# A change to a kernel

A Trainium2 kernel in Tile for eight cores. Each change is traced through the code before it is run; then its result is given, and at the end why.

## The inputs

From the reference program:

~~~python
D_MODEL = 2048
BATCH = 1
SEQ = 256
DEPTH = 1
CHUNK = 64
D_MIX = D_MODEL
D_ATTN = D_MIX // 2
D_POOL = D_MIX - D_ATTN
HEAD_DIM = 128
N_HEADS = D_ATTN // HEAD_DIM
POOL_WINDOWS = (2, 4, 8, 16)
N_POOL_GROUPS = len(POOL_WINDOWS)
POOL_GROUP_DIM = D_POOL // N_POOL_GROUPS
D_FF = ((8 * D_MODEL // 3 + 127) // 128) * 128
Q_BLOCK = 128
N_MOD = 9
D_IN_PROJ = 3 * D_ATTN + N_HEADS + D_POOL
EPS = 1e-6
kernel_name = "hybrid_fox_pool_macaron_block"
_drawn_inputs = setup_float32
def setup_float32(seed: int = 0) -> dict:
    key = jax.random.key(0)
    ks = jax.random.split(key, 20)
    L = DEPTH
    return {
        "x": _nrm(ks[0], (BATCH, SEQ, D_MODEL), 1.0),
        "c": _nrm(ks[1], (BATCH, D_MODEL), 1.0),
        "w_ada": _nrm(ks[2], (L, D_MODEL, N_MOD * D_MODEL), 0.5 * D_MODEL ** -0.5),
        "b_ada": _nrm(ks[3], (L, N_MOD * D_MODEL), 0.02),
        "ffn1_norm_g": 1.0 + _nrm(ks[4], (L, D_MODEL), 0.05),
        "ffn1_w_in": _nrm(ks[5], (L, D_MODEL, 2 * D_FF), D_MODEL ** -0.5),
        "ffn1_w_out": _nrm(ks[6], (L, D_FF, D_MODEL), D_FF ** -0.5),
        "mix_norm_g": 1.0 + _nrm(ks[7], (L, D_MODEL), 0.05),
        "w_in": _nrm(ks[8], (L, D_MODEL, D_IN_PROJ), D_MODEL ** -0.5),
        "b_forget": jax.random.uniform(ks[9], (L, N_HEADS), jnp.float32, 1.0, 4.0),
        "q_norm_g": 1.0 + _nrm(ks[10], (L, HEAD_DIM), 0.05),
        "k_norm_g": 1.0 + _nrm(ks[11], (L, HEAD_DIM), 0.05),
        "pool_w": _nrm(ks[12], (L, N_POOL_GROUPS, POOL_GROUP_DIM, POOL_GROUP_DIM), POOL_GROUP_DIM ** -0.5),
        "pool_scale": 1.0 + _nrm(ks[13], (L, D_POOL), 0.1),
        "w_out": _nrm(ks[14], (L, D_MIX, D_MODEL), D_MIX ** -0.5),
        "ffn2_norm_g": 1.0 + _nrm(ks[15], (L, D_MODEL), 0.05),
        "ffn2_w_in": _nrm(ks[16], (L, D_MODEL, 2 * D_FF), D_MODEL ** -0.5),
        "ffn2_w_out": _nrm(ks[17], (L, D_FF, D_MODEL), D_FF ** -0.5),
        "final_norm_g": 1.0 + _nrm(ks[18], (D_MODEL,), 0.05),
    }
def setup_float32(seed=0):
    import zlib
    import numpy as np
    out = dict(_drawn_inputs(seed))
    spreads = {}
    factors = {'b_ada': 2.884,
     'ffn1_norm_g': 7.48,
     'mix_norm_g': 5.109,
     'q_norm_g': 8.0,
     'k_norm_g': 8.0,
     'pool_scale': 2.864,
     'ffn2_norm_g': 7.303}
    for name, (base, spread) in spreads.items():
        noise = np.random.default_rng([zlib.crc32(name.encode()), seed]).standard_normal(out[name].shape)
        drawn = base * np.exp(spread * noise) if base else spread * noise
        out[name] = __import__('jax').numpy.asarray(drawn.astype(out[name].dtype))
    for name, factor in factors.items():
        out[name] = (out[name] * factor).astype(out[name].dtype)
    return out
def setup_inputs():
    return {k: jnp.asarray(v).astype(jnp.bfloat16) for k, v in setup_float32(0).items()}
~~~

## The kernel

This version passes the check below.

~~~python
import concourse.bass as bass
from concourse import mybir
BF = mybir.dt.bfloat16
F32 = mybir.dt.float32
I32 = mybir.dt.int32
AF = mybir.ActivationFunctionType
ALU = mybir.AluOpType
AX = mybir.AxisListType
GROUPS = [list(range(8))]
FF = 688
EPS = 1e-6
NEG = -1.0e30
KT = [(0, 128), (128, 128), (256, 128), (384, 128), (512, 128), (640, 48)]
CB = [(0, 256), (256, 256), (512, 176)]
AG_GROUPS = [[0, 1], [2], [3, 4], [5], [6, 7], [8]]
def input_shard_spec():
    a = ("core_a", "core_b", "hbm")
    return {
        "c": (None, a),
        "w_ada": (None, a, None),
        "ffn1_w_out": (None, a, None),
        "ffn2_w_out": (None, a, None),
        "b_forget": (None, a),
    }
def kernel(tc, ins, outs):
    nc = tc.nc
    out = outs[0]
    V, A, T, P = nc.vector, nc.scalar, nc.tensor, nc.gpsimd
    pid = nc.sync.partition_id()
    grp = pid // 2
    vgrp = nc.vector.partition_id() // 2
    def mm(o, l, r, start, stop):
        return T.matmul(o, l, r, start=start, stop=stop)
    with tc.sbuf_pool(name="const", bufs=1) as cp, tc.sbuf_pool(
        name="wts", bufs=1
    ) as wp, tc.sbuf_pool(name="act", bufs=1) as ap_, tc.psum_pool(
        name="ps", bufs=1
    ) as pp:
        def bank(i, shape=(128, 512), dt=F32, name="bk"):
            return pp.tile(list(shape), dt, name=f"{name}{i}", tag=f"b{i}", bufs=1)
        gath = [
            cp.tile([36, len(g), 512], BF, name=f"gath{i}")
            for i, g in enumerate(AG_GROUPS)
        ]
        rs = [cp.tile([128, 2048], BF, name=f"rs{h}") for h in range(2)]
        hz = [cp.tile([128, 128, 16], BF, name=f"hz{h}") for h in range(2)]
        ofull = [hz[h][:].rearrange("p t k -> p (t k)").rearrange("p (r f) -> p r f", r=8) for h in range(2)]
        shared = [t[:] for t in gath + rs + hz]
        coll = tc.collective(replica_groups=GROUPS, shared_outs=shared, sems=26)
        cc = coll.__enter__()
        nsem = [0]
        def send(dst, src, acquire=None, **pat):
            sem = cc.sems[nsem[0]]
            nsem[0] += 1
            inc = cc.remote_dma_broadcast_einops(dst, src, remote_sem=sem, **pat)
            cc.wait_inc(sem, inc, acquire=[acquire if acquire is not None else dst])
        man = tc.manual_schedule()
        man.__enter__()
        wdmas = []
        def wdma(o, i, depth=4):
            d = nc.sync.dma_start(out=o, in_=i)
            if len(wdmas) >= depth:
                tc.add_manual_dep(
                    d.ins,
                    wdmas[-depth].ins.name,
                    mybir.DependencyInfo(
                        mybir.DependencyClass.Sync, mybir.DependencyReason.DATA
                    ),
                    reason="queue depth",
                )
            wdmas.append(d)
            return d
        xin, zns = [], []
        def load_x(h):
            t = wp.tile([128, 2048], BF, name=f"x{h}", tag="wo", bufs=6)
            zns.append(wp.tile([128, 2048], BF, name=f"zn{h}", tag="wo", bufs=6))
            nc.sync.dma_start(out=t[:], in_=ins["x"][0, h * 128 : h * 128 + 128, :])
            xin.append(t)
        ada_src = ins["w_ada"][0].rearrange("(k p) n -> p k n", p=128)
        ada_w = {}
        def load_ada(c):
            t = wp.tile([128, 2, 2048], BF, name="ada", bufs=3)
            for q in range(2):
                wdma(
                    t[:, :, q * 1024 : q * 1024 + 1024],
                    ada_src[:, :, c * 2048 + q * 1024 : c * 2048 + q * 1024 + 1024],
                )
            ada_w[c] = t
        def load_win(name):
            src = ins[name][0].rearrange("(k p) (two n) -> p k two n", p=128, two=2)
            ts = []
            for k in range(16):
                t = wp.tile([128, 2, FF], BF, name="win", bufs=16)
                wdma(t[:], src[:, k, :, bass.ds(pid * FF, FF)])
                ts.append(t)
            return ts
        def load_wo(name):
            src = ins[name][0]
            ts = []
            for o, n in KT:
                t = wp.tile([128, 2048], BF, name="wo", bufs=6)
                wdma(t[0:n, :], src[o : o + n, :])
                ts.append(t)
            return ts
        cv = cp.tile([2, 128], BF, name="cv")
        A.dma_start(out=cv[:], in_=ins["c"][0, :].rearrange("(k p) -> k p", p=128))
        load_x(0)
        load_ada(0)
        load_ada(1)
        vecs = cp.tile([52, 128], BF, name="vecs")
        for i, n in enumerate(["ffn1_norm_g", "mix_norm_g", "ffn2_norm_g"]):
            A.dma_start(
                out=vecs[i * 16 : i * 16 + 16, :],
                in_=ins[n][0, :].rearrange("(k p) -> k p", p=128),
            )
        A.dma_start(out=vecs[48:49, :], in_=ins["q_norm_g"][0:1, :])
        A.dma_start(out=vecs[49:50, :], in_=ins["k_norm_g"][0:1, :])
        nc.sync.dma_start(
            out=vecs[50:51, :], in_=ins["pool_scale"][0:1, bass.ds(pid * 128, 128)]
        )
        nc.sync.dma_start(
            out=vecs[51:52, :], in_=ins["pool_scale"][0:1, bass.ds(pid * 128, 128)]
        )
        bsrc = ins["b_ada"][0, :].rearrange("(c a f) -> a c f", c=9, a=4)
        A.dma_start(out=gath[0][32:36, :, :], in_=bsrc[:, 0:2, :])
        load_x(1)
        xo = cp.tile([32, 2048], BF, name="xo")
        for h in range(2):
            nc.sync.dma_start(
                out=xo[h * 16 : h * 16 + 16, :],
                in_=ins["x"][0, bass.ds(pid * 16 + h * 128, 16), :],
            )
        win1 = load_win("ffn1_w_in")
        for i, g in list(enumerate(AG_GROUPS))[1:]:
            nc.sync.dma_start(out=gath[i][32:36, :, :], in_=bsrc[:, g[0] : g[-1] + 1, :])
        bfg = cp.tile([128, 1], BF, name="bfg")
        nc.sync.dma_start(out=bfg[:], in_=ins["b_forget"][0:1, 0:1].to_broadcast([128, 1]))
        gfin = cp.tile([128, 256], BF, name="gfin")
        for b in range(8):
            nc.sync.dma_start(
                out=gfin[b * 16 : b * 16 + 16, :],
                in_=ins["final_norm_g"][b * 256 : b * 256 + 256]
                .unsqueeze(0)
                .to_broadcast([16, 256]),
            )
        vi = cp.tile([128, 128], F32, name="vi")
        P.iota(vi[:], [[1, 128]], base=0, channel_multiplier=-1, allow_small_or_imprecise_dtypes=True)
        ri = cp.tile([36, 1], I32, name="ri")
        P.iota(ri[:], [[0, 1]], base=0, channel_multiplier=1)
        fi = cp.tile([128, 128], F32, name="fi")
        P.iota(fi[:], [[1, 128]], base=1, channel_multiplier=0, allow_small_or_imprecise_dtypes=True)
        vm = cp.tile([128, 128], I32, name="vm")
        P.iota(vm[:], [[1, 128]], base=128, channel_multiplier=-1)
        bi = cp.tile([128, 128], F32, name="bi")
        P.iota(bi[:], [[1, 8], [0, 16]], base=0, channel_multiplier=0, allow_small_or_imprecise_dtypes=True)
        ident = cp.tile([128, 128], BF, name="ident")
        V.tensor_scalar(ident[:], vi[:], 0.0, None, op0=ALU.is_equal)
        rif = cp.tile([36, 1], F32, name="rif")
        V.tensor_scalar(ri[:], ri[:], 3, None, op0=ALU.bitwise_and)
        V.tensor_copy(rif[:], ri[:])
        sel4 = cp.tile([36, 4], BF, name="sel4")
        V.tensor_scalar(sel4[:], fi[0:36, 0:4], -1.0, rif[:, 0:1], op0=ALU.add, op1=ALU.is_equal)
        epsb = cp.tile([128, 1], F32, name="epsb")
        V.memset(epsb[:], EPS)
        def rsqrt_v(dst, src, n, scale):
            w = ap_.tile([128, 2, n], F32, name=f"rsq{n}", bufs=2)
            m, t, y = w[:, 0, :], w[:, 1, :], dst
            V.tensor_scalar(m, src, -0.5 * scale, -0.5 * EPS, op0=ALU.mult, op1=ALU.add)
            V.tensor_scalar(
                y.bitcast(I32), m.bitcast(I32), -0.5, 519526879.0, op0=ALU.mult, op1=ALU.add
            )
            for _ in range(3):
                V.tensor_mul(t, y, y)
                V.tensor_mul(t, t, m)
                V.scalar_tensor_tensor(y, t, 1.5, y, op0=ALU.add, op1=ALU.mult)
        def rsqrt_a(dst, src, scale):
            A.activation(dst, src, AF.Ln, scale=scale, bias=epsb[:, 0:1])
            A.activation(dst, dst, AF.Exp, scale=-0.5)
        pc = bank(5, (128, 2), BF, "pc")
        T.transpose(pc[:], cv[:], ident[0:2, 0:2])
        cact = cp.tile([128, 2], F32, name="cact")
        A.activation(cact[:], pc[:], AF.Silu)
        cb = cp.tile([128, 2, 32], BF, name="cb")
        V.tensor_copy(cb[:], cact[:].unsqueeze(2).to_broadcast([128, 2, 32]))
        zT = []
        def prep_x(h, banks):
            ss = ap_.tile([128, 4], F32, name="ssx", bufs=2)
            zn = zns[h]
            x = xin[h]
            A.activation(zn[:, 0:1024], x[:, 0:1024], AF.Square, accum_out=ss[:, 0:1])
            V.scalar_tensor_tensor(
                zn[:, 1024:2048], x[:, 1024:2048], 1.0, x[:, 1024:2048],
                op0=ALU.mult, op1=ALU.mult, accum_out=ss[:, 1:2],
            )
            V.tensor_add(ss[:, 2:3], ss[:, 0:1], ss[:, 1:2])
            rsqrt_v(ss[:, 3:4], ss[:, 2:3], 1, 1.0 / 2048)
            for g, b in enumerate(banks):
                V.tensor_scalar(
                    zn[:, g * 1024 : g * 1024 + 1024], x[:, g * 1024 : g * 1024 + 1024],
                    ss[:, 3:4], None, op0=ALU.mult,
                )
                t = bank(b, (128, 8, 128), BF, "zT")
                for k in range(8):
                    T.transpose(t[:, k, :], zn[:, g * 1024 + k * 128 : g * 1024 + k * 128 + 128], ident[:])
                zT.append(t)
        prep_x(0, (6, 7))
        parts = {}
        chunk_of = {c: (i, j) for i, g in enumerate(AG_GROUPS) for j, c in enumerate(g)}
        def ada_mm(c, b):
            i, j = chunk_of[c]
            if j == 0:
                parts[i] = cp.tile([128, 2, 512], BF, name="part", bufs=2)
            pa = bank(b, name="pa")
            for k in range(2):
                for a in range(4):
                    T.matmul(
                        pa[32 * a : 32 * a + 32, :],
                        cb[:, k, :],
                        ada_w[c][:, k, a * 512 : a * 512 + 512],
                        start=k == 0,
                        stop=k == 1,
                        tile_position=(0, 32 * a),
                    )
            A.activation(parts[i][:, j, :], pa[:], AF.Copy)
            if j == len(AG_GROUPS[i]) - 1:
                send(
                    gath[i][0:32, :, :].rearrange("p c f -> p (c f)"),
                    parts[i][0:128:32, 0 : j + 1, :].rearrange("p c f -> p (c f)"),
                    acquire=gath[i][0:32, :, :],
                    repeat="R a f -> S (R a) f",
                )
        ada_mm(0, 0)
        ada_mm(1, 1)
        pv = bank(5, (128, 52), BF, "pv")
        T.transpose(pv[:], vecs[:], ident[0:52, 0:52])
        gcol = cp.tile([128, 52], F32, name="gcol")
        V.tensor_copy(gcol[:], pv[:])
        prep_x(1, (3, 4))
        modc = cp.tile([128, 9, 16], F32, name="modc")
        def mods(i, b):
            g = AG_GROUPS[i]
            pm = bank(b, (128, 2, 16), F32, "pm")
            for j, c in enumerate(g):
                for q in range(4):
                    mm(pm[:, j, q:16:4], gath[i][:, j, q * 128 : q * 128 + 128], sel4[:], True, True)
                if c % 3 == 0:
                    V.tensor_copy(modc[:, c, :], pm[:, j, :])
                elif c % 3 == 1:
                    s = c // 3
                    V.scalar_tensor_tensor(
                        modc[:, c, :], pm[:, j, :], 1.0, gcol[:, s * 16 : s * 16 + 16],
                        op0=ALU.add, op1=ALU.mult,
                    )
                else:
                    V.tensor_scalar(modc[:, c, :], pm[:, j, :], 1.0 if c == 5 else 0.5, None, op0=ALU.mult)
        mods(0, 2)
        h1 = wp.tile([128, 2, 16, 128], BF, tag="wu", name="h1", bufs=1)
        for h in range(2):
            for k in range(16):
                src = zT[h * 2 + k // 8][:, k % 8, :]
                if k % 2 == 0:
                    V.tensor_scalar(
                        h1[:, h, k, :], src, modc[:, 1, k : k + 1], modc[:, 0, k : k + 1],
                        op0=ALU.mult, op1=ALU.add,
                    )
                else:
                    A.activation(
                        h1[:, h, k, :], src, AF.Identity,
                        scale=modc[:, 1, k : k + 1], bias=modc[:, 0, k : k + 1],
                    )
        wo1 = load_wo("ffn1_w_out")
        load_ada(2)
        x32 = cp.tile([128, 2, 16, 16], F32, name="x32")
        def own_x(b):
            px = bank(b, (128, 16, 32), BF, "px")
            for k in range(16):
                T.transpose(px[:, k, :], xo[:, k * 128 : k * 128 + 128], ident[0:32, 0:32])
            V.tensor_copy(x32[:], px[:].rearrange("p k (h t) -> p h t k", h=2))
        def ffn_in(pw, lhs, w, k):
            for (o, n), p in zip(CB, pw):
                mm(p[:, 0 : 2 * n], lhs(k), w[k][:, :, o : o + n], k == 0, k == 15)
        def ffn_act(pw):
            a = ap_.tile([128, FF], BF, name="actv", bufs=2)
            for (o, n), p in zip(CB, pw):
                s = ap_.tile([128, 256], F32, name="silu", bufs=2)
                A.activation(s[:, 0:n], p[:, 0:n], AF.Silu)
                V.tensor_mul(a[:, o : o + n], s[:, 0:n], p[:, n : 2 * n])
            return a
        def ffn_T(a, b):
            pt = bank(b, (128, 6, 128), BF, "pt")
            aT = ap_.tile([128, 6, 128], BF, name="actT", bufs=2)
            for i, (o, n) in enumerate(KT):
                T.transpose(pt[0:n, i, :], a[:, o : o + n], ident[:])
                if i == 1:
                    A.activation(aT[:, 0:2, :], pt[:, 0:2, :], AF.Copy)
                if i == 3:
                    V.tensor_copy(aT[:, 2:4, :], pt[:, 2:4, :])
            A.activation(aT[:, 4, :], pt[:, 4, :], AF.Copy)
            V.tensor_copy(aT[0:48, 5, :], pt[0:48, 5, :])
            return aT
        def evac(y, j, p):
            o = y[:, j * 512 : j * 512 + 512]
            if j % 2:
                V.tensor_copy(o, p)
            else:
                A.activation(o, p, AF.Copy)
        def y_tile():
            return ap_.tile([128, 2048], BF, name="y", bufs=2)
        def rs_send(h, y, i):
            c = slice(i * 1024, i * 1024 + 1024)
            send(rs[h][:, c], y[:, c], rearrange="R (S t) f -> S (R t) f", sizes={"t": 16})
        sel16 = cp.tile([128, 16], BF, name="sel16")
        ones = cp.tile([128, 128], F32, name="ones")
        def chain1(h, s, bk):
            V_ = V
            t = ap_.tile([128, 16, 16], F32, name="t3", bufs=2)
            q = ap_.tile([128, 16, 16], F32, name="sq", bufs=2)
            r = ap_.tile([128, 16], F32, name="red", bufs=2)
            ps = bk[:, 0:256].rearrange("p (t k) -> p t k", k=16)
            for k in range(16):
                mm(ps[:, :, k], rs[h][:, k * 128 : k * 128 + 128], sel16[:], True, True)
            V_.tensor_mul(t[:], ps, modc[:, 3 * s + 2, :].unsqueeze(1).to_broadcast([128, 16, 16]))
            V_.tensor_add(x32[:, h], x32[:, h], t[:])
            V_.tensor_mul(q[:], x32[:, h], x32[:, h])
            V_.tensor_reduce(r[:], q[:], axis=AX.X, op=ALU.add)
            return r
        def chain2(h, s, bk, r):
            mm(bk[:, 256:272], ones[:], r[:], True, True)
            rr = ap_.tile([128, 16], F32, name="rr", bufs=2)
            rsqrt_a(rr[:], bk[:, 256:272], 1.0 / 2048)
            return rr
        def chain3(h, s, rr):
            xs = ap_.tile([128, 16, 16], F32, name="xs", bufs=2)
            hl = ap_.tile([128, 16, 16], BF, name="hl", bufs=2)
            bc = lambda c: modc[:, c, :].unsqueeze(1).to_broadcast([128, 16, 16])
            V.tensor_mul(xs[:], x32[:, h], bc(3 * s + 1))
            V.tensor_mul(xs[:], xs[:], rr[:].unsqueeze(2).to_broadcast([128, 16, 16]))
            V.tensor_add(hl[:], xs[:], bc(3 * s))
            send(
                hz[h][:].rearrange("p t k -> p (t k)").rearrange("p (r f) -> p r f", r=8),
                hl[:].rearrange("p t k -> p (t k)"),
                acquire=hz[h][:],
                repeat="R p f -> S p R f",
            )
        lh1 = [lambda k, h=h: h1[:, h, k, :] for h in range(2)]
        lhh = [lambda k, h=h: hz[h][:, :, k] for h in range(2)]
        wA = [bank(i, name="w") for i in (0, 1, 2)]
        wB = None
        kb = 0
        for k in range(16):
            ffn_in(wA, lh1[0], win1, k)
            if k >= 6 and k % 3 != 2:
                if wB is None:
                    wB = [bank(i, name="w") for i in (3, 4, 5)]
                ffn_in(wB, lh1[1], win1, kb)
                kb += 1
        aA = ffn_act(wA)
        V.tensor_scalar(vm[:], vm[:], 15, None, op0=ALU.bitwise_and)
        V.tensor_scalar(sel16[:], vm[:, 0:16], 0.0, None, op0=ALU.is_equal)
        V.memset(ones[:], 1.0)
        s2 = cp.tile([128, 128], F32, name="s2")
        V.tensor_scalar(s2[:], vm[:], 0.0, None, op0=ALU.is_equal)
        for _ in range(2):
            ffn_in(wB, lh1[1], win1, kb)
            kb += 1
        aTA = ffn_T(aA, 7)
        own_x(7)
        oA = [bank(i, name="o") for i in (0, 1, 2, 6)]
        def out_k(o, aT, w, k):
            n = KT[k][1]
            for j in range(4):
                mm(o[j][:], aT[0:n, k, :], w[k][0:n, j * 512 : j * 512 + 512], k == 0, k == 5)
        for k in range(6):
            out_k(oA, aTA, wo1, k)
            if k < 3 and kb < 16:
                ffn_in(wB, lh1[1], win1, kb)
                kb += 1
        yA = y_tile()
        for j in range(4):
            evac(yA, j, oA[j][:])
            if j % 2:
                rs_send(0, yA, j // 2)
        while kb < 16:
            ffn_in(wB, lh1[1], win1, kb)
            kb += 1
        load_ada(3)
        load_ada(4)
        ada_mm(2, 7)
        aB = ffn_act(wB)
        aTB = ffn_T(aB, 7)
        wqkv = wp.tile([128, 16, 3, 128], BF, name="wqkv")
        wu = wp.tile([128, 16, 257], BF, tag="wu", name="wu", bufs=1)
        msrc = ins["w_in"][0].rearrange("(k p) n -> p k n", p=128)
        wdma(wu[:, :, 256:257], msrc[:, :, bass.ds(pid + 3072, 1)])
        qsrc = ins["w_in"][0][:, 0:3072].rearrange("(k p) (three n) -> p k three n", p=128, three=3)
        for k in range(0, 16, 4):
            for i in range(3):
                wdma(wqkv[:, k : k + 4, i, :], qsrc[:, k : k + 4, i, bass.ds(pid * 128, 128)])
            wdma(wu[:, k : k + 4, 0:256], msrc[:, k : k + 4, bass.ds(grp * 256 + 3080, 256)])
        wpool = wp.tile([128, 2, 128], BF, name="wpool")
        wdma(
            wpool[:],
            ins["pool_w"][0].rearrange("g (i c) d -> c (g i) d", i=2)[
                :, bass.ds(grp * 2, 2), bass.ds((pid % 2) * 128, 128)
            ],
        )
        wmo = wp.tile([128, 2, 2048], BF, name="wmo", bufs=1)
        for i in range(2):
            wdma(wmo[:, i, :], ins["w_out"][0, bass.ds(pid * 128 + i * 1024, 128), :])
        def out_j(y, h, aT, w, j, b):
            o = bank(b, name="o")
            for k in range(6):
                n = KT[k][1]
                mm(o[:], aT[0:n, k, :], w[k][0:n, j * 512 : j * 512 + 512], k == 0, k == 5)
            evac(y, j, o[:])
        yB = y_tile()
        out_j(yB, 1, aTB, wo1, 0, 3)
        mods(1, 5)
        ada_mm(3, 7)
        cA = bank(6, name="chain")
        rA = chain1(0, 0, cA)
        out_j(yB, 1, aTB, wo1, 1, 4)
        rs_send(1, yB, 0)
        rrA = chain2(0, 0, cA, rA)
        out_j(yB, 1, aTB, wo1, 2, 3)
        ada_mm(4, 7)
        out_j(yB, 1, aTB, wo1, 3, 4)
        rs_send(1, yB, 1)
        mods(2, 5)
        chain3(0, 1, rrA)
        tri = cp.tile([128, 2, 128], BF, name="tri")
        V.tensor_scalar(tri[:, 0, :], vi[:], 0.0, None, op0=ALU.is_ge)
        V.memset(tri[:, 1, :], 1.0)
        cmask = cp.tile([128, 128], BF, name="cmask")
        V.tensor_scalar(cmask[:], vi[:], 0.0, NEG, op0=ALU.is_gt, op1=ALU.mult)
        nb = cp.tile([128, 1], F32, name="nb")
        V.tensor_copy(nb[:], bfg[:])
        gq = cp.tile([128, 1], F32, name="gq")
        V.tensor_scalar(gq[:], gcol[:, 48:49], 128.0**-0.5, None, op0=ALU.mult)
        load_ada(5)
        cB = bank(6, name="chain")
        rB = chain1(1, 0, cB)
        rrB = chain2(1, 0, cB, rB)
        chain3(1, 1, rrB)
        wt = cp.tile([128, 4], F32, name="wt")
        for g in range(4):
            V.memset(wt[:, g : g + 1], float(2 << g))
        wc = cp.tile([128, 3], F32, name="wc")
        V.tensor_copy(wc[:, 0:1], wt[:, bass.ds(vgrp, 1)])
        V.reciprocal(wc[:, 1:2], wc[:, 0:1])
        V.tensor_scalar(wc[:, 2:3], wc[:, 0:1], -128.0, None, op0=ALU.add)
        band = cp.tile([128, 3, 128], BF, name="band")
        bt = cp.tile([128, 2, 128], F32, name="bt")
        V.tensor_scalar(bt[:, 0, :], vi[:], wc[:, 0:1], None, op0=ALU.is_lt)
        V.scalar_tensor_tensor(bt[:, 0, :], vi[:], 0.0, bt[:, 0, :], op0=ALU.is_ge, op1=ALU.mult)
        V.scalar_tensor_tensor(band[:, 1, :], bt[:, 0, :], wc[:, 1:2], ident[:], op0=ALU.mult, op1=ALU.subtract)
        V.tensor_scalar(bt[:, 1, :], fi[:], wc[:, 0:1], None, op0=ALU.min)
        V.reciprocal(bt[:, 1, :], bt[:, 1, :])
        V.tensor_mul(bt[:, 0, :], bt[:, 0, :], bt[:, 1, :])
        V.tensor_sub(band[:, 0, :], bt[:, 0, :], ident[:])
        V.tensor_scalar(band[:, 2, :], vi[:], wc[:, 2:3], wc[:, 1:2], op0=ALU.is_lt, op1=ALU.mult)
        kT = cp.tile([128, 2, 128], BF, name="kT")
        vv = cp.tile([128, 2, 128], BF, name="vv")
        uu = cp.tile([128, 2, 256], BF, name="uu")
        nlf = cp.tile([128, 2, 2, 128], BF, name="nlf")
        def qkvu(h, b0, b1):
            pq, pu = bank(b0, name="pq"), bank(b1, (128, 257), F32, "pu")
            for k in range(16):
                mm(pq[:, 0:384], lhh[h](k), wqkv[:, k, :, :].rearrange("p a f -> p (a f)"), k == 0, k == 15)
                mm(pu[:], lhh[h](k), wu[:, k, :], k == 0, k == 15)
            return pq, pu
        def attn1(h, pq, pu):
            ss = ap_.tile([128, 4], F32, name="ssq", bufs=2)
            junk = ap_.tile([128, 2, 128], F32, name="junk", bufs=2)
            z = ap_.tile([128, 4], F32, name="zf", bufs=2)
            for i in range(2):
                A.activation(junk[:, i, :], pq[:, i * 128 : i * 128 + 128], AF.Square, accum_out=ss[:, i : i + 1])
            V.tensor_scalar(z[:, 0:1], pu[:, 256:257], nb[:, 0:1], -1.0, op0=ALU.add, op1=ALU.mult)
            V.scalar_tensor_tensor(z[:, 1:2], z[:, 0:1], -1.0, z[:, 0:1], op0=ALU.mult, op1=ALU.max)
            rsqrt_a(ss[:, 2:4], ss[:, 0:2], 1.0 / 128)
            A.activation(z[:, 2:3], z[:, 1:2], AF.Exp, scale=-1.0)
            A.activation(z[:, 2:3], z[:, 2:3], AF.Ln, bias=1.0)
            qk = ap_.tile([128, 2, 128], BF, name="qk", bufs=2)
            V.tensor_scalar(qk[:, 0, :], pq[:, 0:128], ss[:, 2:3], None, op0=ALU.mult)
            V.tensor_scalar(qk[:, 1, :], pq[:, 128:256], ss[:, 3:4], None, op0=ALU.mult)
            V.scalar_tensor_tensor(z[:, 3:4], z[:, 0:1], 0.0, z[:, 2:3], op0=ALU.max, op1=ALU.add)
            V.tensor_copy(nlf[:, h, 0, :], z[:, 3:4].to_broadcast([128, 128]))
            V.tensor_sub(nlf[:, h, 1, :], z[:, 3:4].to_broadcast([128, 128]), nlf[:, h, 0, :])
            A.activation(uu[:, h, :], pu[:, 0:256], AF.Copy)
            V.tensor_copy(vv[:, h, :], pq[:, 256:384])
            return qk
        def attn2(h, qk, b):
            pt = bank(b, (128, 2, 128), BF, "pqt")
            for i in range(2):
                T.transpose(pt[:, i, :], qk[:, i, :], ident[:])
            qT = ap_.tile([128, 128], BF, name="qT", bufs=2)
            V.tensor_scalar(qT[:], pt[:, 0, :], gq[:, 0:1], None, op0=ALU.mult)
            A.activation(kT[:, h, :], pt[:, 1, :], AF.Copy, scale=gcol[:, 49:50])
            return qT
        def attn3(h, qT, b):
            n = h + 1
            N = 128 * n
            S = bank(b, (128, 256), F32, "S")
            tr2 = tri[:].rearrange("p a b -> p (a b)")
            for lo in range(2):
                mm(S[:, 0:N], nlf[:, 0, lo, :], tr2[:, 0:N], lo == 0, False)
                if h:
                    mm(S[:, 128:256], nlf[:, 1, lo, :], tri[:, 0, :], False, False)
            mm(S[:, N - 128 : N], ident[:], cmask[:], False, False)
            mm(S[:, 0:N], qT[:], kT[:, 0:n, :].rearrange("p a b -> p (a b)"), False, True)
            st = ap_.tile([128, 4], F32, name="st", bufs=2)
            V.tensor_reduce(st[:, 0:1], S[:, 0:N], axis=AX.X, op=ALU.max, negate=True)
            pr = ap_.tile([128, 256], F32, name="pr", bufs=2)
            A.activation(pr[:, 0:N], S[:, 0:N], AF.Exp, bias=st[:, 0:1], accum_out=st[:, 1:2])
            V.reciprocal(st[:, 2:3], st[:, 1:2])
            pn = ap_.tile([128, 2, 128], BF, name="pn", bufs=2)
            V.tensor_scalar(pn[:, 0:n, :].rearrange("p a b -> p (a b)"), pr[:, 0:N], st[:, 2:3], None, op0=ALU.mult)
            return pn
        def pool1(h, mixT, b1, b2):
            pp1 = bank(b1, (128, 2, 128), F32, "pp1")
            for i in range(2):
                mm(pp1[:, i, :], uu[:, h, i * 128 : i * 128 + 128], band[:, h, :], True, h == 0)
                if h:
                    mm(pp1[:, i, :], uu[:, 0, i * 128 : i * 128 + 128], band[:, 2, :], False, True)
            pT = ap_.tile([128, 2, 128], BF, name="pT", bufs=2)
            A.activation(pT[:], pp1[:], AF.Copy)
            pp2 = bank(b2, (128, 128), F32, "pp2")
            for i in range(2):
                mm(pp2[:], wpool[:, i, :], pT[:, i, :], i == 0, i == 1)
            A.activation(mixT[:, 1, :], pp2[:], AF.Copy, scale=gcol[:, 50:51])
        def attn4(h, pn, mixT, b1, b2):
            n = h + 1
            ppt = bank(b1, (128, 2, 128), BF, "ppt")
            for i in range(n):
                T.transpose(ppt[:, i, :], pn[:, i, :], ident[:])
            pnT = ap_.tile([128, 2, 128], BF, name="pnT", bufs=2)
            V.tensor_copy(pnT[:, 0:n, :], ppt[:, 0:n, :])
            po = bank(b2, (128, 128), F32, "po")
            for i in range(n):
                mm(po[:], vv[:, i, :], pnT[:, i, :], i == 0, i == n - 1)
            V.tensor_copy(mixT[:, 0, :], po[:])
        def mix_out(h, mixT, banks):
            y = y_tile()
            for j in range(4):
                o = bank(banks[j % len(banks)], name="o")
                for k in (1, 0):
                    mm(o[:], mixT[:, k, :], wmo[:, k, j * 512 : j * 512 + 512], k == 1, k == 0)
                evac(y, j, o[:])
                if j % 2:
                    rs_send(h, y, j // 2)
        def mix_tile():
            return ap_.tile([128, 2, 128], BF, name="mixT", bufs=2)
        pqA, puA = qkvu(0, 0, 1)
        qkA = attn1(0, pqA, puA)
        pqB, puB = qkvu(1, 2, 3)
        load_ada(6)
        load_ada(7)
        qTA = attn2(0, qkA, 4)
        pnA = attn3(0, qTA, 5)
        mA = mix_tile()
        pool1(0, mA, 4, 6)
        qkB = attn1(1, pqB, puB)
        qTB = attn2(1, qkB, 7)
        attn4(0, pnA, mA, 4, 6)
        mix_out(0, mA, (0, 1))
        pnB = attn3(1, qTB, 2)
        mB = mix_tile()
        pool1(1, mB, 7, 3)
        ada_mm(5, 5)
        load_ada(8)
        win2 = load_win("ffn2_w_in")
        wo2 = load_wo("ffn2_w_out")
        attn4(1, pnB, mB, 7, 3)
        mix_out(1, mB, (4, 5))
        mods(3, 7)
        ada_mm(6, 7)
        cA = bank(6, name="chain")
        rA = chain1(0, 1, cA)
        ada_mm(7, 7)
        rrA = chain2(0, 1, cA, rA)
        mods(4, 7)
        chain3(0, 2, rrA)
        ada_mm(8, 7)
        identf = cp.tile([128, 128], F32, name="identf")
        V.tensor_scalar(identf[:], vi[:], 0.0, None, op0=ALU.is_equal)
        selg = cp.tile([36, 2, 128], BF, name="selg")
        rg = cp.tile([36, 2], F32, name="rg")
        for hf in range(2):
            V.tensor_scalar(rg[:, hf : hf + 1], rif[:], 2.0, float(hf), op0=ALU.mult, op1=ALU.add)
            V.tensor_scalar(selg[:, hf, :], bi[0:36, :], rg[:, hf : hf + 1], None, op0=ALU.is_equal)
        gate = cp.tile([128, 256], F32, name="gate")
        xf = cp.tile([128, 2, 256], F32, name="xf")
        def to_rows(h, b):
            xc = ap_.tile([128, 2, 8, 16], F32, name="xc", bufs=1)
            V.tensor_copy(xc[:], x32[:, h].rearrange("p t (b j) -> p j b t", j=2))
            pr = bank(b, (128, 256), F32, "rows")
            for j in range(2):
                mm(pr[:, j * 128 : j * 128 + 128], xc[:, j].rearrange("p b t -> p (b t)"), identf[:], True, True)
            V.tensor_copy(xf[:, h, :], pr[:])
        wA = [bank(i, name="w") for i in (0, 1, 2)]
        wB = None
        kb = 0
        for k in range(16):
            ffn_in(wA, lhh[0], win2, k)
            if k == 0:
                cB = bank(6, name="chain")
                rB = chain1(1, 1, cB)
            if k == 1:
                rrB = chain2(1, 1, cB, rB)
                chain3(1, 2, rrB)
            if k == 3:
                to_rows(0, 7)
                to_rows(1, 7)
            if k == 4:
                pg = bank(7, (128, 256), F32, "pg")
                for hf in range(2):
                    mm(pg[:], selg[:, hf, :], gath[5][:, 0, hf * 256 : hf * 256 + 256], hf == 0, hf == 1)
                V.tensor_scalar(gate[:], pg[:], 0.5, None, op0=ALU.mult)
            if k >= 6 and k % 3 != 2:
                if wB is None:
                    wB = [bank(i, name="w") for i in (3, 4, 5)]
                ffn_in(wB, lhh[1], win2, kb)
                kb += 1
        aA = ffn_act(wA)
        for _ in range(2):
            ffn_in(wB, lhh[1], win2, kb)
            kb += 1
        aTA = ffn_T(aA, 7)
        oA = [bank(i, name="o") for i in (0, 1, 2, 6)]
        for k in range(6):
            out_k(oA, aTA, wo2, k)
            if k < 3 and kb < 16:
                ffn_in(wB, lhh[1], win2, kb)
                kb += 1
        yA = y_tile()
        for j in range(4):
            evac(yA, j, oA[j][:])
        def fin_send(h, y):
            send(
                rs[h][:].rearrange("p (r f) -> p r f", r=8), y[:],
                acquire=rs[h][:],
                rearrange="R (S t) (b f) -> S (b t) R f", sizes={"t": 16, "b": 8},
            )
        fin_send(0, yA)
        while kb < 16:
            ffn_in(wB, lhh[1], win2, kb)
            kb += 1
        aB = ffn_act(wB)
        aTB = ffn_T(aB, 7)
        yB = y_tile()
        def fin1(h, b):
            bk = bank(b, name="fin")
            for r in range(8):
                mm(bk[:, 0:256], ident[:], rs[h][:, r * 256 : r * 256 + 256], r == 0, r == 7)
            t = ap_.tile([128, 256], F32, name="t3", bufs=2)
            junk = ap_.tile([128, 256], F32, name="junk", bufs=2)
            ss = ap_.tile([128, 2], F32, name="ssf", bufs=2)
            V.tensor_mul(t[:], bk[:, 0:256], gate[:])
            V.tensor_add(xf[:, h, :], xf[:, h, :], t[:])
            V.scalar_tensor_tensor(
                junk[:], xf[:, h, :], 1.0, xf[:, h, :], op0=ALU.mult, op1=ALU.mult, accum_out=ss[:, 0:1]
            )
            return bk, ss
        def fin2(h, bk, ss):
            mm(bk[:, 256:257], s2[:], ss[:, 0:1], True, True)
            rsqrt_a(ss[:, 1:2], bk[:, 256:257], 1.0 / 2048)
            o = ap_.tile([128, 256], BF, name="on", bufs=2)
            V.scalar_tensor_tensor(o[:], xf[:, h, :], ss[:, 1:2], gfin[:], op0=ALU.mult, op1=ALU.mult)
            send(ofull[h], o[:], acquire=hz[h][:], repeat="R p f -> S p R f")
        def fin3(h):
            dst = out[0, h * 128 : h * 128 + 128, :].rearrange("(r t) (b f) -> b t r f", r=8, b=8)
            for b in range(8):
                (nc.sync if b % 2 else nc.scalar).dma_start(
                    out=dst[b], in_=ofull[h][b * 16 : b * 16 + 16, :, :]
                )
        out_j(yB, 1, aTB, wo2, 0, 3)
        fA = fin1(0, 6)
        out_j(yB, 1, aTB, wo2, 1, 4)
        out_j(yB, 1, aTB, wo2, 2, 3)
        fin2(0, *fA)
        out_j(yB, 1, aTB, wo2, 3, 4)
        fin_send(1, yB)
        fin3(0)
        fB = fin1(1, 0)
        fin2(1, *fB)
        fin3(1)
        man.__exit__(None, None, None)
        coll.__exit__(None, None, None)
~~~

## The check

Each version is built for the chip and then run in the instruction-level simulator with its race detector on. The run must end, and the outputs must be finite and agree with the reference within bounds. A version can fail by a data race, a semaphore race, a deadlock, NaN or inf, wrong values, a read of memory that it has not written, or a refusal by the build. The simulator fills memory that was never written with NaN and refuses most reads of bytes that still belong to an earlier tile. Tile gives a tile its slot at its first write; tiles of one tag take their slots in the order in which the code first writes them, while other ready work may be reordered; a deadlock over slots is found when the kernel is built.

## Change 1, to the kernel above

~~~diff
--- before.py
+++ after.py
@@ -57,18 +57,25 @@
         man = tc.manual_schedule()
         man.__enter__()
         wdmas = []
-        def wdma(o, i, depth=4):
+        def wdma(o, i, rate=330.0):
             d = nc.sync.dma_start(out=o, in_=i)
-            if len(wdmas) >= depth:
+            n = 2
+            for v in o.shape:
+                n *= v
+            ahead, j = 0.0, len(wdmas) - 1
+            while j >= 0 and ahead < 2.4:
+                ahead += wdmas[j][1]
+                j -= 1
+            if j >= 0:
                 tc.add_manual_dep(
                     d.ins,
-                    wdmas[-depth].ins.name,
+                    wdmas[j][0].ins.name,
                     mybir.DependencyInfo(
                         mybir.DependencyClass.Sync, mybir.DependencyReason.DATA
                     ),
                     reason="queue depth",
                 )
-            wdmas.append(d)
+            wdmas.append((d, n / rate / 1e3))
             return d
         xin, zns = [], []
         def load_x(h):
@@ -80,10 +87,10 @@
         ada_w = {}
         def load_ada(c):
             t = wp.tile([128, 2, 2048], BF, name="ada", bufs=3)
-            for q in range(2):
+            for q in range(4):
                 wdma(
-                    t[:, :, q * 1024 : q * 1024 + 1024],
-                    ada_src[:, :, c * 2048 + q * 1024 : c * 2048 + q * 1024 + 1024],
+                    t[:, :, q * 512 : q * 512 + 512],
+                    ada_src[:, :, c * 2048 + q * 512 : c * 2048 + q * 512 + 512],
                 )
             ada_w[c] = t
         def load_win(name):
@@ -91,7 +98,8 @@
             ts = []
             for k in range(16):
                 t = wp.tile([128, 2, FF], BF, name="win", bufs=16)
-                wdma(t[:], src[:, k, :, bass.ds(pid * FF, FF)])
+                for a in range(2):
+                    wdma(t[:, a, :], src[:, k, a, bass.ds(pid * FF, FF)])
                 ts.append(t)
             return ts
         def load_wo(name):
@@ -99,7 +107,8 @@
             ts = []
             for o, n in KT:
                 t = wp.tile([128, 2048], BF, name="wo", bufs=6)
-                wdma(t[0:n, :], src[o : o + n, :])
+                for q in range(2):
+                    wdma(t[0:n, q * 1024 : q * 1024 + 1024], src[o : o + n, q * 1024 : q * 1024 + 1024])
                 ts.append(t)
             return ts
         cv = cp.tile([2, 128], BF, name="cv")
@@ -162,48 +171,51 @@
         V.tensor_scalar(sel4[:], fi[0:36, 0:4], -1.0, rif[:, 0:1], op0=ALU.add, op1=ALU.is_equal)
         epsb = cp.tile([128, 1], F32, name="epsb")
         V.memset(epsb[:], EPS)
-        def rsqrt_v(dst, src, n, scale):
-            w = ap_.tile([128, 2, n], F32, name=f"rsq{n}", bufs=2)
+        def rsqrt(dst, src, n, scale, E=V):
+            w = ap_.tile([128, 2, n], F32, name=f"rsq{n}", bufs=4)
             m, t, y = w[:, 0, :], w[:, 1, :], dst
-            V.tensor_scalar(m, src, -0.5 * scale, -0.5 * EPS, op0=ALU.mult, op1=ALU.add)
-            V.tensor_scalar(
+            E.tensor_scalar(m, src, -0.5 * scale, -0.5 * EPS, op0=ALU.mult, op1=ALU.add)
+            E.tensor_scalar(
                 y.bitcast(I32), m.bitcast(I32), -0.5, 519526879.0, op0=ALU.mult, op1=ALU.add
             )
             for _ in range(3):
-                V.tensor_mul(t, y, y)
-                V.tensor_mul(t, t, m)
-                V.scalar_tensor_tensor(y, t, 1.5, y, op0=ALU.add, op1=ALU.mult)
-        def rsqrt_a(dst, src, scale):
-            A.activation(dst, src, AF.Ln, scale=scale, bias=epsb[:, 0:1])
-            A.activation(dst, dst, AF.Exp, scale=-0.5)
+                E.tensor_mul(t, y, y)
+                E.tensor_mul(t, t, m)
+                E.scalar_tensor_tensor(y, t, 1.5, y, op0=ALU.add, op1=ALU.mult)
+        zT = [None, None]
+        def prep_x(h):
+            ss = ap_.tile([128, 4], F32, name="ssx", bufs=2)
+            zn, x = zns[h], xin[h]
+            if h == 0:
+                A.activation(zn[:, 0:1024], x[:, 0:1024], AF.Square, accum_out=ss[:, 0:1])
+                V.scalar_tensor_tensor(
+                    zn[:, 1024:2048], x[:, 1024:2048], 1.0, x[:, 1024:2048],
+                    op0=ALU.mult, op1=ALU.mult, accum_out=ss[:, 1:2],
+                )
+                V.tensor_add(ss[:, 2:3], ss[:, 0:1], ss[:, 1:2])
+                rsqrt(ss[:, 3:4], ss[:, 2:3], 1, 1.0 / 2048)
+                for g in range(2):
+                    c = slice(g * 1024, g * 1024 + 1024)
+                    V.tensor_scalar(zn[:, c], x[:, c], ss[:, 3:4], None, op0=ALU.mult)
+            else:
+                A.activation(zn[:], x[:], AF.Square, accum_out=ss[:, 2:3])
+                rsqrt(ss[:, 3:4], ss[:, 2:3], 1, 1.0 / 2048, P)
+                for g in range(2):
+                    c = slice(g * 1024, g * 1024 + 1024)
+                    P.tensor_scalar(zn[:, c], x[:, c], ss[:, 3:4], None, op0=ALU.mult)
+        def prep_T(h, banks):
+            ts = [bank(b, (128, 8, 128), BF, "zT") for b in banks]
+            for k in range(16):
+                T.transpose(ts[k % 2][:, k // 2, :], zns[h][:, k * 128 : k * 128 + 128], ident[:])
+            zT[h] = ts
+        prep_x(0)
         pc = bank(5, (128, 2), BF, "pc")
         T.transpose(pc[:], cv[:], ident[0:2, 0:2])
         cact = cp.tile([128, 2], F32, name="cact")
         A.activation(cact[:], pc[:], AF.Silu)
         cb = cp.tile([128, 2, 32], BF, name="cb")
-        V.tensor_copy(cb[:], cact[:].unsqueeze(2).to_broadcast([128, 2, 32]))
-        zT = []
-        def prep_x(h, banks):
-            ss = ap_.tile([128, 4], F32, name="ssx", bufs=2)
-            zn = zns[h]
-            x = xin[h]
-            A.activation(zn[:, 0:1024], x[:, 0:1024], AF.Square, accum_out=ss[:, 0:1])
-            V.scalar_tensor_tensor(
-                zn[:, 1024:2048], x[:, 1024:2048], 1.0, x[:, 1024:2048],
-                op0=ALU.mult, op1=ALU.mult, accum_out=ss[:, 1:2],
-            )
-            V.tensor_add(ss[:, 2:3], ss[:, 0:1], ss[:, 1:2])
-            rsqrt_v(ss[:, 3:4], ss[:, 2:3], 1, 1.0 / 2048)
-            for g, b in enumerate(banks):
-                V.tensor_scalar(
-                    zn[:, g * 1024 : g * 1024 + 1024], x[:, g * 1024 : g * 1024 + 1024],
-                    ss[:, 3:4], None, op0=ALU.mult,
-                )
-                t = bank(b, (128, 8, 128), BF, "zT")
-                for k in range(8):
-                    T.transpose(t[:, k, :], zn[:, g * 1024 + k * 128 : g * 1024 + k * 128 + 128], ident[:])
-                zT.append(t)
-        prep_x(0, (6, 7))
+        A.activation(cb[:], cact[:].unsqueeze(2).to_broadcast([128, 2, 32]), AF.Copy)
+        prep_T(0, (6, 7))
         parts = {}
         chunk_of = {c: (i, j) for i, g in enumerate(AG_GROUPS) for j, c in enumerate(g)}
         def ada_mm(c, b):
@@ -221,7 +233,8 @@
                         stop=k == 1,
                         tile_position=(0, 32 * a),
                     )
-            A.activation(parts[i][:, j, :], pa[:], AF.Copy)
+            A.activation(parts[i][:, j, 0:256], pa[:, 0:256], AF.Copy)
+            V.tensor_copy(parts[i][:, j, 256:512], pa[:, 256:512])
             if j == len(AG_GROUPS[i]) - 1:
                 send(
                     gath[i][0:32, :, :].rearrange("p c f -> p (c f)"),
@@ -235,7 +248,7 @@
         T.transpose(pv[:], vecs[:], ident[0:52, 0:52])
         gcol = cp.tile([128, 52], F32, name="gcol")
         V.tensor_copy(gcol[:], pv[:])
-        prep_x(1, (3, 4))
+        prep_x(1)
         modc = cp.tile([128, 9, 16], F32, name="modc")
         def mods(i, b):
             g = AG_GROUPS[i]
@@ -254,20 +267,21 @@
                 else:
                     V.tensor_scalar(modc[:, c, :], pm[:, j, :], 1.0 if c == 5 else 0.5, None, op0=ALU.mult)
         mods(0, 2)
-        h1 = wp.tile([128, 2, 16, 128], BF, tag="wu", name="h1", bufs=1)
-        for h in range(2):
+        h1 = [hz[h][:].rearrange("p t k -> p (t k)").rearrange("p (k t) -> p k t", k=16) for h in range(2)]
+        def modulate(h):
             for k in range(16):
-                src = zT[h * 2 + k // 8][:, k % 8, :]
+                src = zT[h][k % 2][:, k // 2, :]
                 if k % 2 == 0:
                     V.tensor_scalar(
-                        h1[:, h, k, :], src, modc[:, 1, k : k + 1], modc[:, 0, k : k + 1],
+                        h1[h][:, k, :], src, modc[:, 1, k : k + 1], modc[:, 0, k : k + 1],
                         op0=ALU.mult, op1=ALU.add,
                     )
                 else:
                     A.activation(
-                        h1[:, h, k, :], src, AF.Identity,
+                        h1[h][:, k, :], src, AF.Identity,
                         scale=modc[:, 1, k : k + 1], bias=modc[:, 0, k : k + 1],
                     )
+        modulate(0)
         wo1 = load_wo("ffn1_w_out")
         load_ada(2)
         x32 = cp.tile([128, 2, 16, 16], F32, name="x32")
@@ -327,7 +341,7 @@
         def chain2(h, s, bk, r):
             mm(bk[:, 256:272], ones[:], r[:], True, True)
             rr = ap_.tile([128, 16], F32, name="rr", bufs=2)
-            rsqrt_a(rr[:], bk[:, 256:272], 1.0 / 2048)
+            rsqrt(rr[:], bk[:, 256:272], 16, 1.0 / 2048)
             return rr
         def chain3(h, s, rr):
             xs = ap_.tile([128, 16, 16], F32, name="xs", bufs=2)
@@ -342,13 +356,16 @@
                 acquire=hz[h][:],
                 repeat="R p f -> S p R f",
             )
-        lh1 = [lambda k, h=h: h1[:, h, k, :] for h in range(2)]
+        lh1 = [lambda k, h=h: h1[h][:, k, :] for h in range(2)]
         lhh = [lambda k, h=h: hz[h][:, :, k] for h in range(2)]
         wA = [bank(i, name="w") for i in (0, 1, 2)]
         wB = None
         kb = 0
         for k in range(16):
             ffn_in(wA, lh1[0], win1, k)
+            if k == 2:
+                prep_T(1, (3, 4))
+                modulate(1)
             if k >= 6 and k % 3 != 2:
                 if wB is None:
                     wB = [bank(i, name="w") for i in (3, 4, 5)]
@@ -389,13 +406,13 @@
         aB = ffn_act(wB)
         aTB = ffn_T(aB, 7)
         wqkv = wp.tile([128, 16, 3, 128], BF, name="wqkv")
-        wu = wp.tile([128, 16, 257], BF, tag="wu", name="wu", bufs=1)
+        wu = wp.tile([128, 16, 257], BF, name="wu")
         msrc = ins["w_in"][0].rearrange("(k p) n -> p k n", p=128)
         wdma(wu[:, :, 256:257], msrc[:, :, bass.ds(pid + 3072, 1)])
         qsrc = ins["w_in"][0][:, 0:3072].rearrange("(k p) (three n) -> p k three n", p=128, three=3)
         for k in range(0, 16, 4):
             for i in range(3):
-                wdma(wqkv[:, k : k + 4, i, :], qsrc[:, k : k + 4, i, bass.ds(pid * 128, 128)])
+                wdma(wqkv[:, k : k + 4, i, :], qsrc[:, k : k + 4, i, bass.ds(pid * 128, 128)], 180.0)
             wdma(wu[:, k : k + 4, 0:256], msrc[:, k : k + 4, bass.ds(grp * 256 + 3080, 256)])
         wpool = wp.tile([128, 2, 128], BF, name="wpool")
         wdma(
@@ -406,7 +423,11 @@
         )
         wmo = wp.tile([128, 2, 2048], BF, name="wmo", bufs=1)
         for i in range(2):
-            wdma(wmo[:, i, :], ins["w_out"][0, bass.ds(pid * 128 + i * 1024, 128), :])
+            for q in range(2):
+                wdma(
+                    wmo[:, i, q * 1024 : q * 1024 + 1024],
+                    ins["w_out"][0, bass.ds(pid * 128 + i * 1024, 128), q * 1024 : q * 1024 + 1024],
+                )
         def out_j(y, h, aT, w, j, b):
             o = bank(b, name="o")
             for k in range(6):
@@ -477,7 +498,7 @@
                 A.activation(junk[:, i, :], pq[:, i * 128 : i * 128 + 128], AF.Square, accum_out=ss[:, i : i + 1])
             V.tensor_scalar(z[:, 0:1], pu[:, 256:257], nb[:, 0:1], -1.0, op0=ALU.add, op1=ALU.mult)
             V.scalar_tensor_tensor(z[:, 1:2], z[:, 0:1], -1.0, z[:, 0:1], op0=ALU.mult, op1=ALU.max)
-            rsqrt_a(ss[:, 2:4], ss[:, 0:2], 1.0 / 128)
+            rsqrt(ss[:, 2:4], ss[:, 0:2], 2, 1.0 / 128, P if h else V)
             A.activation(z[:, 2:3], z[:, 1:2], AF.Exp, scale=-1.0)
             A.activation(z[:, 2:3], z[:, 2:3], AF.Ln, bias=1.0)
             qk = ap_.tile([128, 2, 128], BF, name="qk", bufs=2)
@@ -551,36 +572,35 @@
         def mix_tile():
             return ap_.tile([128, 2, 128], BF, name="mixT", bufs=2)
         pqA, puA = qkvu(0, 0, 1)
+        load_ada(6)
+        load_ada(7)
+        win2 = load_win("ffn2_w_in")
+        ada_mm(5, 7)
+        load_ada(8)
+        wo2 = load_wo("ffn2_w_out")
         qkA = attn1(0, pqA, puA)
         pqB, puB = qkvu(1, 2, 3)
-        load_ada(6)
-        load_ada(7)
         qTA = attn2(0, qkA, 4)
         pnA = attn3(0, qTA, 5)
         mA = mix_tile()
         pool1(0, mA, 4, 6)
         qkB = attn1(1, pqB, puB)
+        attn4(0, pnA, mA, 4, 6)
+        mix_out(0, mA, (0, 1, 4, 5))
         qTB = attn2(1, qkB, 7)
-        attn4(0, pnA, mA, 4, 6)
-        mix_out(0, mA, (0, 1))
         pnB = attn3(1, qTB, 2)
         mB = mix_tile()
         pool1(1, mB, 7, 3)
-        ada_mm(5, 5)
-        load_ada(8)
-        win2 = load_win("ffn2_w_in")
-        wo2 = load_wo("ffn2_w_out")
+        ada_mm(6, 6)
+        ada_mm(7, 6)
         attn4(1, pnB, mB, 7, 3)
-        mix_out(1, mB, (4, 5))
-        mods(3, 7)
-        ada_mm(6, 7)
+        mods(3, 6)
+        mix_out(1, mB, (0, 1, 4, 5))
         cA = bank(6, name="chain")
         rA = chain1(0, 1, cA)
-        ada_mm(7, 7)
+        mods(4, 7)
         rrA = chain2(0, 1, cA, rA)
-        mods(4, 7)
         chain3(0, 2, rrA)
-        ada_mm(8, 7)
         identf = cp.tile([128, 128], F32, name="identf")
         V.tensor_scalar(identf[:], vi[:], 0.0, None, op0=ALU.is_equal)
         selg = cp.tile([36, 2, 128], BF, name="selg")
@@ -611,11 +631,6 @@
             if k == 3:
                 to_rows(0, 7)
                 to_rows(1, 7)
-            if k == 4:
-                pg = bank(7, (128, 256), F32, "pg")
-                for hf in range(2):
-                    mm(pg[:], selg[:, hf, :], gath[5][:, 0, hf * 256 : hf * 256 + 256], hf == 0, hf == 1)
-                V.tensor_scalar(gate[:], pg[:], 0.5, None, op0=ALU.mult)
             if k >= 6 and k % 3 != 2:
                 if wB is None:
                     wB = [bank(i, name="w") for i in (3, 4, 5)]
@@ -626,6 +641,7 @@
             ffn_in(wB, lhh[1], win2, kb)
             kb += 1
         aTA = ffn_T(aA, 7)
+        ada_mm(8, 7)
         oA = [bank(i, name="o") for i in (0, 1, 2, 6)]
         for k in range(6):
             out_k(oA, aTA, wo2, k)
@@ -642,6 +658,10 @@
                 rearrange="R (S t) (b f) -> S (b t) R f", sizes={"t": 16, "b": 8},
             )
         fin_send(0, yA)
+        pg = bank(7, (128, 256), F32, "pg")
+        for hf in range(2):
+            mm(pg[:], selg[:, hf, :], gath[5][:, 0, hf * 256 : hf * 256 + 256], hf == 0, hf == 1)
+        V.tensor_scalar(gate[:], pg[:], 0.5, None, op0=ALU.mult)
         while kb < 16:
             ffn_in(wB, lhh[1], win2, kb)
             kb += 1
@@ -663,15 +683,16 @@
             return bk, ss
         def fin2(h, bk, ss):
             mm(bk[:, 256:257], s2[:], ss[:, 0:1], True, True)
-            rsqrt_a(ss[:, 1:2], bk[:, 256:257], 1.0 / 2048)
+            rsqrt(ss[:, 1:2], bk[:, 256:257], 1, 1.0 / 2048)
             o = ap_.tile([128, 256], BF, name="on", bufs=2)
             V.scalar_tensor_tensor(o[:], xf[:, h, :], ss[:, 1:2], gfin[:], op0=ALU.mult, op1=ALU.mult)
             send(ofull[h], o[:], acquire=hz[h][:], repeat="R p f -> S p R f")
         def fin3(h):
             dst = out[0, h * 128 : h * 128 + 128, :].rearrange("(r t) (b f) -> b t r f", r=8, b=8)
-            for b in range(8):
-                (nc.sync if b % 2 else nc.scalar).dma_start(
-                    out=dst[b], in_=ofull[h][b * 16 : b * 16 + 16, :, :]
+            for q in range(2):
+                (nc.scalar if h and q else nc.sync).dma_start(
+                    out=dst[q * 4 : q * 4 + 4],
+                    in_=ofull[h][q * 64 : q * 64 + 64].rearrange("(b t) r f -> b t r f", b=4),
                 )
         out_j(yB, 1, aTB, wo2, 0, 3)
         fA = fin1(0, 6)
~~~

### Trace

1. The diff in order.
   - `wdma`: the throttle goes from four DMAs back to about 2.4 us of earlier transfers.
   - `load_ada`, `load_win`, `load_wo`, `wmo`: the same bytes in smaller DMAs.
   - `rsqrt`: replaces `rsqrt_v` and `rsqrt_a`, on V or P; tags `rsq1/2/16`, bufs 4.
   - `prep_x(1)`: moved to A and P; `prep_T` transposes into banks 6,7 and 3,4, alternating by k.
   - `cb`: written by A. `ada_mm`: evacuation split between A and V.
   - `h1`: now a view of `hz`. `wu` no longer shares a tag. `prep_T(1)` and `modulate(1)` run at k == 2.
   - Mixer: `win2`, `wo2`, `ada_mm(5)` earlier; `mix_out` uses banks 0,1,4,5; `mods(3)` uses bank 6.
   - `ada_mm(8,7)` and `pg` move later. `fin2` uses `rsqrt`. `fin3` goes from eight DMAs to two per half.

2. `wdma`. Each ada piece is 128·2·512·2 = 262144 bytes, 0.79 us. The first pieces find j below 0 and get no edge. Four pieces reach 3.18 us, so piece 4 depends on piece 0. The target is always an earlier DMA on `nc.sync`, so no edge points forward. The 4096-byte `wu` column only makes the walk go further back. Closed.

3. DMA splits. `load_ada` q = 0..3 covers 0..2047; `load_win` a = 0,1 covers both halves; `load_wo` and `wmo` cover 0..2047. All bytes are written.

4. `rsqrt` numerics. m = -0.5(scale·x + EPS). Its bits are those of 0.5x less 2^31, so the seed is 519526879 + 2^30 - 0.5·bits(0.5x), the usual inverse-root seed; three Newton steps `y(1.5 + m y²)` follow. Widths: `chain2` has 16 columns, `attn1` 2, `fin2` 1, each matching its `w`. P receives only `ss`, in SBUF, for h = 1; the PSUM sources of `chain2` and `fin2` stay on V. The Trainium skill's GPSIMD page says the ordinary elementwise path computes in fp32, so the bit trick gives the same kind of result there. Whether P has `scalar_tensor_tensor` as an instruction is not stated by the skill; a small residue stays.

5. Tag `wo`, 6 slots. First writes in code order: x0, x1, zn0, zn1, then wo1[0..5]. wo1[0], wo1[1] take free slots; wo1[2..5] need x0, x1, zn0, zn1 released. Is wo1[5] stuck, since zn1 is read by `prep_T(1)` further down, at k == 2? That DMA waits on the sync queue. The transposes need zn1 (x1 loaded earlier, then A and P), banks 3,4 with no earlier tile, and PE work for k = 0..2, which needs win1[0..2], ahead of wo1 on that queue. `h1[0]` needs `mods(0)`, whose send comes before `load_wo`. Nothing on PE's path waits for wo1[5] or the DMAs behind it. No cycle, although the slot is freed by code that is printed later.

6. `h1` in `hz`. `h1[h][:, k, :]` is columns 128k..128k+127 of 2048 and all 16 are written before use. Can another core's `chain3(0,1)` broadcast overwrite hz[0] while this core still reads h1[0]? That core's `chain1(0,0)` reads rs[0] after `cc.wait_inc` on sends from all cores, this one included. This core's send carries `yA`, made from `oA`, from `aTA`, from `aA`, which reads the k = 15 results in all three `wA` banks. Every read of h1[0] therefore precedes the send. The same chain through `yB` protects hz[1]. Closed by data.

7. Banks. zT[1] in 3,4 is consumed by `modulate(1)` before `wB` opens at k = 6. `prep_T` puts even k in one bank for V and odd k in the other for A. In `ada_mm`, A reads `pa[:, 0:256]` and V reads `pa[:, 256:512]` in one bank; the Trainium skill's PSUM page names two engines on one bank and quadrant a collision, so an order is required. Both reads are of one tile, and Tile orders a same-bank pair of two engines within a tensor. Closed.

8. Mixer order. ada 6, 7 take the slots of 3, 4, already used; ada 8 takes that of 5, and `ada_mm(5, 7)` stands before `load_ada(8)`. win2 and wo2 reuse win1 and wo1, whose last readers stand earlier. `mix_out(0)` opens bank 0 after pqA, 1 after puA, 4 after po/ppt, 5 after S: all consumed earlier. `attn3(1)` in bank 2 follows `attn1(1)`. `chain1(0,1)` reads modc 5 after `mods(3, 6)`; `chain3(0,2)` reads 6 and 7 after `mods(4, 7)`. Sends are 6 + 8 + 4 + 2 + 2 = 22 of 26.

9. `ada_mm(8, 7)` follows `ffn_T` in bank 7; gath[5] is acquired by its send; `pg` then writes `gate`, and `fin1` reads it later. parts[5] reuses parts[3], already sent.

10. `fin3`. `dst[q*4:q*4+4]` has shape [4,16,8,256] with strides 256, 2048, 32768, 1. The source, `ofull[h][q*64 : q*64 + 64].rearrange("(b t) r f -> b t r f", b=4)`, has the same shape; b steps 16 partitions and t one. Values: partition b·16+t pairs with dst[b, t], as the old loop did, so the flat reading is right for q = 0 and 1. Is the form safe? The Trainium skill's DMA page warns that a non-leading SBUF dim that steps whole partitions builds and mis-addresses on the chip. Here b and t are adjacent and collapse exactly into 64 partitions, since 16·row is t's full extent; if the pair is kept separate, t falls under the warning. The destination does not collapse, so four dims remain on that side. Which form is emitted, and how many dims the builder takes, is not in the printed lines.

11. Space. Growth is the extra `rsq` buffers, some hundreds of bytes, plus `wu` keeping the slot that `h1` shared. Small.

12. Weighing. No fault is certain. The riskiest new access among the races, h1 inside the remotely written `hz`, is closed by the `yA`/`yB` sends ahead of `chain1`. The open risks are the four-dim store in `fin3` (refusal or misaddressing) and P's `scalar_tensor_tensor`. The logical indices agree, so the forecast leans to a pass, with a refusal by the build as the main alternative.

Verdict before the run: it passes the check (chance of passing: 62 in 100).

### Result

The version was refused by the build.

~~~text
ValueError: I-316: Engine Pool is invalid for TensorScalarPtr instruction. Must be DVE. A scalar_tensor_tensor runs only on the Vector engine (DVE), and the compiler refuses the program. Use nc.vector.scalar_tensor_tensor
~~~

## Trying a fix

Step 12, after step 4, left P's `scalar_tensor_tensor` as an open risk, and I-316 is that risk come true: with `E` set to P, `E.scalar_tensor_tensor` in `rsqrt` names Pool. `prep_x(1)` and `attn1(1)` both pass P. Splitting the instruction inside `rsqrt` mends both calls.

~~~diff
--- before.py
+++ after.py
@@ -182,5 +182,9 @@
                 E.tensor_mul(t, y, y)
                 E.tensor_mul(t, t, m)
-                E.scalar_tensor_tensor(y, t, 1.5, y, op0=ALU.add, op1=ALU.mult)
+                if E is P:
+                    E.tensor_scalar(t, t, 1.5, None, op0=ALU.add)
+                    E.tensor_mul(y, t, y)
+                else:
+                    E.scalar_tensor_tensor(y, t, 1.5, y, op0=ALU.add, op1=ALU.mult)
         zT = [None, None]
         def prep_x(h):
~~~

On P the step becomes `t + 1.5` and then a product with `y`, the same arithmetic in forms `rsqrt` already uses there, with no new tile. V keeps the fused form. The refusal may have hidden others: P's `tensor_scalar` with the pointer scalar `ss[:, 3:4]`, the integer seed on P, and the four-dim store of `fin3`. The traced orders look sound, so a pass is somewhat likelier than not. Chance of passing: 62 in 100.

The patched version was refused by the build.

~~~text
ValueError: Unable to balance aps with more than 3 dims for APs out and hz0_118 with shapes [4, 16, 8, 256] and [4, 128, 1, 256]; aps [[256, 4], [2048, 16], [32768, 8], [1, 256]] and [[32768, 4], [256, 128], [1, 1], [1, 256]]
Generated at kernel.py:697
ant_traceback:   File "test.py", line 546, in test_kernel
_ret = kernel(tc, ins, outs)
File "kernel.py", line 708, in kernel
fin3(0)
File "kernel.py", line 697, in fin3
(nc.scalar if h and q else nc.sync).dma_start(
I-1640:  SP DMACopy wait:S[PE_88]>=550 wait:S[DMAHOSTGEN0_88]>=96 wait:S[collective_7_88]>=16 wait:S[collective_15_88]>=16 wait:S[collective_19_88]>=16 out=[sym_ap(out)] in=[sym_ap(hz0_118)] queue=qSPDynamicHW mode=Copy oob_is_err=True cce_op=AluOpType.bypass single_packet=False ant_dge_precooked=False  update:S[DMAHW5_88]+=16 layer=timed_kernel
~~~

### A second try, on top of the first

The first cause held: I-316 is gone, and construction reached `fin3(0)`, whose fault the Pool refusal had hidden. The message names `out` and `hz0_118` in the copy at line 697. The change gives one DMA four blocks `b`, so `out` is walked by [256, 4], [2048, 16], [32768, 8], [1, 256]. No neighbouring steps merge: 256 is not 16·2048, and 16·2048 is 32768 but `r` is the inner of the two there. The source folds `t` and `r` into 128 runs of 256, yet the pair cannot be balanced within 3 dims. A repair has to drop one dim. Fixing `b` leaves `[16, 8, 256]` against 16 whole partitions, the form of the passing kernel, and no SBUF dim after the first steps partitions. Fixing `r` instead also needs eight DMAs. Both halves use this loop; the change's queue choice stays, with `b > 3` for `q`.

~~~diff
--- before.py
+++ after.py
@@ -694,8 +694,8 @@
         def fin3(h):
             dst = out[0, h * 128 : h * 128 + 128, :].rearrange("(r t) (b f) -> b t r f", r=8, b=8)
-            for q in range(2):
-                (nc.scalar if h and q else nc.sync).dma_start(
-                    out=dst[q * 4 : q * 4 + 4],
-                    in_=ofull[h][q * 64 : q * 64 + 64].rearrange("(b t) r f -> b t r f", b=4),
+            for b in range(8):
+                (nc.scalar if h and b > 3 else nc.sync).dma_start(
+                    out=dst[b],
+                    in_=ofull[h][b * 16 : b * 16 + 16, :, :],
                 )
         out_j(yB, 1, aTB, wo2, 0, 3)
~~~

Each DMA has the three-dim shape that the passing kernel used: eight blocks of 16 partitions and the same 128 rows per half. The other new DMAs were accepted before line 697, and P's pointer-scalar form too. What remains comes after construction: the integer seed on P, and races on `h1` inside `hz`. Those traced clean, so a pass is likelier. Chance of passing: 77 in 100.

The patched version passed the check.

The passing run confirms both patches together, for the check; the patched version was not run on a chip. It cures both refusals and gives up the change's two stores per half for eight, with the queue choice kept.

## Why change 1 failed

The first rule comes from the message: `scalar_tensor_tensor` runs on the Vector engine alone. Before the change each one stood on `V`, because `rsqrt_v` was fixed to it and `rsqrt_a` used activations.

The second rule, from the second run, is that the build must balance the two access patterns of a DMA within 3 dims. The old store took one block `b` per DMA, so `out` had three.

On a chip. The build refuses this version, so no program exists and nothing reaches a chip.

The trace in hindsight. Step 4 went wrong. It reached the exact place, whether P has `scalar_tensor_tensor` as an instruction, and weighed the open question as "a small residue"; step 12 forecast a pass. The printed code gave a hint: the kernel before the change calls `scalar_tensor_tensor` only on `V` and uses `P` for `iota` alone, so nothing printed showed Pool accepting a fused three-operand form.

Step 12 put the four-dim `fin3` store beside it as an open risk, and the second run showed that it was a fault too. Step 10 had counted the dims of the destination rightly and left their limit open. The refusal leaves its other question, of misaddressing on a chip, without a test; the patched version avoids the form.

The order that step 12 relies on for `h1` in `hz` is the acquire of `rs[h]`, which `chain1` reads, and the passing run agrees with it. Step 8's count of 22 sends holds.

Three slips had no part in the results. Step 2 gives piece 4 an edge on piece 0: three pieces sum to 2.38 us, below 2.4, so the walk also counts piece 0 and leaves `j` at -1, and piece 5 is the first to get an edge, on piece 0. Step 8 puts `po` in bank 4, but `attn4(0, pnA, mA, 4, 6)` puts `ppt` in bank 4 and `po` in bank 6. Step 11 counts `wu` as growth, but the shared slot already had the size of `wu`, the larger of the two tiles.

To carry over. When a helper gains an engine parameter, check every instruction in its body against each engine passed in. Here a `scalar_tensor_tensor` written for the Vector engine was refused by the build as soon as one caller passed Pool. When DMAs are merged, count the dims that do not fold on each side: the merged store in `fin3` had four, and the build balances no more than 3.
